# A change to a kernel

A Trainium2 kernel in raw Bass. Each change is traced through the code before it is run; then its result is given, and at the end why.

## The inputs

From the reference program:

~~~python
D_MODEL = 1024
BATCH = 1
SEQ = 512
DEPTH = 1
GRID_W = 64
CTX_LEN = 256
HEAD_DIM = 64
ATTN_HEADS = 8
ATTN_KV_HEADS = 2
GQA_GROUP = ATTN_HEADS // ATTN_KV_HEADS
RET_HEADS = 8
ATTN_WIDTH = ATTN_HEADS * HEAD_DIM
KV_WIDTH = ATTN_KV_HEADS * HEAD_DIM
RET_WIDTH = RET_HEADS * HEAD_DIM
MIX_WIDTH = ATTN_WIDTH + RET_WIDTH
IN_PROJ_WIDTH = ATTN_WIDTH + 2 * KV_WIDTH + 4 * RET_WIDTH
SPLITS = (ATTN_WIDTH, ATTN_WIDTH + KV_WIDTH, ATTN_WIDTH + 2 * KV_WIDTH,
          ATTN_WIDTH + 2 * KV_WIDTH + RET_WIDTH, ATTN_WIDTH + 2 * KV_WIDTH + 2 * RET_WIDTH,
          ATTN_WIDTH + 2 * KV_WIDTH + 3 * RET_WIDTH)
FFN_HIDDEN = -(-8 * D_MODEL // (3 * 256)) * 256
N_MOD = 6
QBLOCK = 128
RET_CHUNK = 128
ROPE_BASE = 10000.0
ATTN_SCALE = HEAD_DIM ** -0.5
EPS = 1e-6
N_MIXERS = 2
N_HY_LAYERS = (DEPTH + N_MIXERS - 1) // N_MIXERS
N_ML_LAYERS = DEPTH // N_MIXERS
SHORT_W = 3
HY_EMB_BANDS = 16
HY_EMB_DIM = 1 + 2 * HY_EMB_BANDS
HY_FILTER_WIDTH = 64
ML_HEADS = 4
def setup_inputs(seed=0):
    out = dict(first_inputs(seed))
    for name, value in second_inputs(seed + 1).items():
        if name != "x":
            out[name + "_2"] = value
    return out
def setup_inputs(seed=0):
    import zlib
    import numpy as np
    out = dict(_drawn_inputs(seed))
    spreads = {}
    factors = {'g_post_mix': 3.685,
     'g_pre_ffn': 2.929,
     'g_post_ffn': 3.753,
     'q_norm_g': 8.0,
     'k_norm_g': 8.0,
     'mod_b_2': 3.708,
     'norm_g_2': 8.0,
     'final_g_2': 19.845,
     'hy_b_in_2': 8.0,
     'hy_sc_b_2': 8.0,
     'hy_f_b1_2': 8.0,
     'hy_f_b2_2': 8.0,
     'hy_f_b3_2': 7.363,
     'hy_freq_2': 8.0,
     'hy_b_out_2': 200.0,
     'ffn_conv_b_2': 58.98}
    for name, (base, spread) in spreads.items():
        noise = np.random.default_rng([zlib.crc32(name.encode()), seed]).standard_normal(out[name].shape)
        drawn = base * np.exp(spread * noise) if base else spread * noise
        out[name] = jnp.asarray(drawn.astype(out[name].dtype))
    for name, factor in factors.items():
        out[name] = (out[name] * factor).astype(out[name].dtype)
    return out
~~~

## The kernel

This version passes the check below. Parts that the changes do not touch are left out, as marked.

~~~python
from contextlib import ExitStack
import numpy as np
import concourse.bass as bass
from concourse import mybir
F32 = mybir.dt.float32
F32R = mybir.dt.float32r
ALU = mybir.AluOpType
ACT = mybir.ActivationFunctionType
P = 128
D = 1024
KT = D // P
L = 512
# ... lines 13 to 60 left out
PHASES = [("mod_a", 4, U1, False), ("w_in", 22, U1, True), ("mod_b", MOD_B, U1, False),
          ("w_out", 8, U1, True), ("ffn_in", 2 * FT, U1, True), ("ffn_out", 16, U2, True),
          ("hy_in", 24, U1, True), ("hy_out", 8, U1, True), ("up", 2 * FT, U1, True), ("down", 16, U2, True)]
# ... lines 64 to 87 left out
def build(nc, xT, ctxT, cols, mats, w, rope, rdist, crow, mod_x, mod_c, posT, fw, fwout, decay, fwd, inv, out):
    def sb(name, at, shape, dt=F32):
        return nc.alloc_sbuf_tensor_at(name, shape, dt, offset=BASE + at)
    with ExitStack() as stack:
# ... lines 92 to 136 left out
        KR = sb("KR", o_r + 38 * K, [P, NPAIR, LA])
# ... lines 138 to 140 left out
        VT = sb("VT", o_t, [P, 2, LA])
# ... lines 142 to 146 left out
        S = sb("S", o_r, [P, 2, 4, NPAIR, P])
# ... lines 148 to 187 left out
        zN = sb("zN", o_r, [P, 4, 512])
# ... lines 189 to 197 left out
        PS = stack.enter_context(nc.psum_tensor("PS", [P, 8, 512], F32))
# ... lines 199 to 256 left out
        k_h, k_hp, k_col, k_f, k_e, k_k = (sem("k_h"), sem("k_hp"), sem("k_col"), sem("k_f"), sem("k_e"),
                                           sem("k_k"))
        k_w, k_max = sem("k_w"), sem("k_max")
        y_b, y_c, y_z, z_tr, z_n, z_f, z_e, z_b, z_y = (
            sem("y_b"), sem("y_c"), sem("y_z"), sem("z_tr"), sem("z_n"), sem("z_f"), sem("z_e"), sem("z_b"),
            sem("z_y"))
        i_mm, i_ev, i_val, i_hi, i_h = sem("i_mm"), sem("i_ev"), sem("i_val"), sem("i_hi"), sem("i_h")
# ... lines 264 to 343 left out
        def _(sp):
# ... lines 345 to 431 left out
            for i in range(8):
                load_static("hy_out", i)
# ... lines 434 to 439 left out
        def split_hi(act, name, i, r=None):
            o, g, n = ORD[name] + i, START[name] + i, WIDTH[name]
            k = 0 if r is None else r
            act.wait_ge(wload[g % RAW], k * 16 + 16 * (g // RAW + 1))
            if o >= 2:
                act.wait_ge(w_done, k * RAW + (o - 1))
            nc.scalar.activation(wsp[:, o % 2, 0, 0:n], wraw[:, g % RAW, 0:n], ACT.Copy).then_inc(w_hi, 1)
        def split_lo(dve, name, i, r=None):
            o, g, n = ORD[name] + i, START[name] + i, WIDTH[name]
            k = 0 if r is None else r
            dve.wait_ge(w_hi, k * RAW + (o + 1))
            nc.vector.tensor_tensor(wsp[:, o % 2, 1, 0:n], wraw[:, g % RAW, 0:n],
                                    wsp[:, o % 2, 0, 0:n].bitcast(F32), ALU.subtract).then_inc(w_lo, 1)
# ... lines 453 to 464 left out
        def _(pe):
# ... lines 466 to 484 left out
            def filter_tile(j):
                c, t, b = j // 4, j % 4, filter_bank(j)
                par, mt = t // 2, t % 2
# ... lines 488 to 491 left out
                for d in range(2):
# ... lines 493 to 495 left out
                    else:
                        mm = nc.tensor.matmul(PS[:, b + d, :], feat[:, mt * 256 + par:(mt + 1) * 256:2],
# ... lines 498 to 518 left out
            def aux(n):
                if n < NV:
# ... lines 521 to 525 left out
                    for t in range(LA // P):
                        dst = PS[:, 6 + t // 4, (t % 4) * P:(t % 4 + 1) * P]
                        if n == 0:
                            tr = nc.tensor.transpose(dst, VT[:, n % 2, t * P:(t + 1) * P], ident[:, :])
                        else:
                            tr = nc.tensor.matmul(dst, VT[:, n % 2, t * P:(t + 1) * P], centre[:, :], start=True,
                                                  stop=True)
                    tr.then_inc(v_tr, 1)
# ... lines 534 to 547 left out
            def key_transposes(i):
# ... lines 549 to 554 left out
                for t in range(NPAIR):
                    tr = nc.tensor.transpose(PS[:, 2, t * P:(t + 1) * P], KR[:, t, j * P:(j + 1) * P],
                                             ident[:, :])
                tr.then_inc(k_tr, 1)
# ... lines 559 to 746 left out
                        pe.wait_ge(w_lo, i * 4 + (ORD[name] + u + 1))
                        if not first:
                            free, base = (free_a, base_a) if u % 2 == 0 else (free_b, base_b)
                            pe.wait_ge(free, i * 2 + (base + u // 2 - 1))
                        split_matmuls(pe, ORD[name] + u, PS[:, u, :], H, range(KT), 0, True, True,
                                      (n_h, normed) if first and u == 0 else None).then_inc(w_done, 1)
                four(0, True)
                with pe.Fori(1, FT // 2) as i:
                    four(i, False)
            def down(name, base_h, free, base):
                def four(i, first, i_last=False):
                    for u in range(4):
                        pe.wait_ge(w_lo, i * 4 + (ORD[name] + u + 1))
                        if not first and u % 2 == 0:
                            pe.wait_ge(free, i * 2 + (base + u // 2 - 1))
                        if name == "ffn_out" and i_last and u == 3:
                            filter_tile(0)
                            filter_tile(1)
                        k0 = u % 2 * FH
                        split_matmuls(pe, ORD[name] + u, PS[:, u // 2, :], hid, range(k0, k0 + FH), k0, u % 2 == 0,
                                      u % 2 == 1, (h_lo, base_h) if first and u < 2 else None).then_inc(w_done, 1)
                four(0, True)
                with pe.Fori(1, 3) as i:
                    four(i, False)
                four(3, False, True)
            pairs("ffn_in", 2 * KT, h_sl, 0, h_val, 0)
            down("ffn_out", 0, n_y, KT)
            total(4)
            def spectrum_part(a, cos_src, sin_src, c, f, b0):
                src = cos_src if a % 2 == 0 else sin_src
                for mt in range(2):
                    mm = nc.tensor.matmul(PS[:, b0 + a, :], fwdt[:, a, mt, f * P:(f + 1) * P],
                                          src[:, (a // 2) * 2 + mt, c * 512:(c + 1) * 512], start=mt == 0,
                                          stop=mt == 1)
                if cos_src is not sin_src and a == 1 and f == 0:
                    for mt in range(2):
                        mm = nc.tensor.matmul(PS[0:1, b0 + a, :], fwdt[:, a, mt, 0:1],
                                              cos_src[:, mt, c * 512:(c + 1) * 512], start=mt == 0, stop=mt == 1)
                return mm
            def filter_spectrum(k, parts):
                for a in parts:
                    if k:
                        pe.wait_ge(k_e, 4 * (k - 1) + a + 1)
                    spectrum_part(a, HP, HM, k // 2, k % 2, 0).then_inc(k_f, 1)
            filter_tile(2)
            filter_tile(3)
            filter_tile(4)
            pe.wait_ge(s_fwd, 16)
            pe.wait_ge(n_y, 2 * KT)
            pe.wait_ge(k_hp, 4)
            filter_spectrum(0, (0,))
            squares_total(5, range(0, 1))
            filter_spectrum(0, (1,))
            squares_total(5, range(1, 3))
            filter_tile(5)
            filter_spectrum(0, (2,))
            squares_total(5, range(3, 5))
            filter_spectrum(0, (3,))
            squares_total(5, range(5, KT))
            filter_tile(6)
            filter_spectrum(1, range(4))
            filter_tile(7)
            pe.wait_ge(k_hp, 8)
            filter_spectrum(2, range(4))
            filter_spectrum(3, range(4))
            def filter_sums():
                pe.wait_ge(k_sum, 2)
                for j in range(KT):
                    mm = nc.tensor.matmul(PS[:, 7, j:j + 1], absum[:, j * P:(j + 1) * P], ones[:, 0:1],
                                          start=True, stop=True)
                mm.then_inc(k_col, 1)
            def hy_unit(n):
                pe.wait_ge(w_lo, ORD["hy_in"] + n + 1)
                if n == 0:
                    pe.wait_ge(k_e, 14)
                elif n >= 2:
                    pe.wait_ge(y_b, n - 1)
# ... lines 824 to 840 stand in the diff
                        pe.wait_ge(z_n, 4 * (k // 2 + 1))
                        if k:
                            pe.wait_ge(z_b, k)
                        else:
                            pe.wait_ge(k_inv, 1)
                    spectrum_part(a, zN, zN, 0, k % 2, 4).then_inc(z_f, 1)
            for n in range(24):
                hy_unit(n)
                if n == 7:
                    filter_sums()
                elif n == 8:
                    z_transposes(0)
                elif n == 9:
                    z_spectrum(0, (0, 1))
                elif n == 10:
                    z_spectrum(0, (2, 3))
                elif n == 12:
                    z_spectrum(1, (0, 1))
                elif n == 13:
                    z_spectrum(1, (2, 3))
                elif n == 16:
                    z_transposes(1)
                elif n == 17:
                    z_spectrum(2, (0, 1))
                elif n == 18:
                    z_spectrum(2, (2, 3))
                elif n == 20:
                    z_spectrum(3, (0, 1))
                elif n == 21:
                    z_spectrum(3, (2, 3))
            pe.wait_ge(s_inv, 16)
            for j in range(KT):
                if j % 4 == 0:
                    pe.wait_ge(z_y, j // 2 + 2)
                    if j == 0:
                        pe.wait_ge(z_n, 8)
                    else:
                        pe.wait_ge(z_b, 4)
                elif j == 2:
                    pe.wait_ge(y_b, 24)
                for par in range(2):
                    for n in range(4):
                        a, f = 2 * par + n // 2, n % 2
                        mm = nc.tensor.matmul(PS[:, inverse_bank(j), par * 256:(par + 1) * 256],
                                              KS[:, j // 4, f, a, (j % 4) * P:(j % 4 + 1) * P], invt[:, a, f, :],
                                              start=n == 0, stop=n == 3)
                mm.then_inc(i_mm, 1)
            for n in range(8):
# ... lines 889 to 894 stand in the diff
            pairs("up", 4 * KT, h_cv, 0, h_val, FT)
            down("down", FT, n_x, 3 * KT)
            total(7)
        @block.scalar
        def _(act):
            own = Own(act, s_act)
            SC = nc.scalar
            def root(k):
                SC.preload_act_table_set("natural_log_exp_and_others")
                if k in PE_SUMS:
                    act.wait_ge(n_acc, acc_base(k + 1))
                else:
                    act.wait_ge(n_ss, totals(k))
                if k >= 2:
                    last_tile(act, k - 1)
                SC.activation(rtmp[:, :], PS[:, 6, :], ACT.Ln, bias=col("eps")).then_inc(n_rt, 1)
                act.wait_ge(n_rt, k + 1)
                SC.activation(rstd[:, :], rtmp[:, :], ACT.Exp, scale=-0.5).then_inc(n_rs, 1)
            def square(q, src, n=L):
                if q >= 2:
                    act.wait_ge(n_acc, acc_base(q // KT) + q % KT - 1)
                SC.activation(sqb[:, q % 2, 0:n], src, ACT.Square).then_inc(n_sq, 1)
            def high(k, kt, dst, shift, n=L):
                wait_tile(act, k, kt)
                SC.activation(dst, tb[:, (k * KT + kt) % 4, 0:n], ACT.Identity, bias=shift).then_inc(n_hi, 1)
            def mod_col(chunk, kt, which=0):
                a = DER["mod"] + 2 * (KT * chunk + kt) + which
                return dert[:, a:a + 1]
            def mod2_col(chunk, kt):
                return der("mod2", KT * chunk + kt)
            act.wait_ge(s_cols, 16)
            SC.activation(der("silu_c", 0, 3 * KT), col("c", 0, 3 * KT), ACT.Silu).then_inc(silu_c, 1)
            act.wait_ge(s_crow, 32)
            for v in range(2):
                SC.activation(crow_t[:, v, :], crow_t[:, v, :], ACT.Silu).then_inc(crow_on, 1)
            SC.activation(der("lg_f", 0, 8), col("dec_f", 0, 8), ACT.Exp).then_inc(m_lg, 1)
            SC.activation(der("lg_b", 0, 8), col("dec_b", 0, 8), ACT.Exp).then_inc(m_lg, 1)
            SC.activation(der("lg_p", 0, 8), col("dec_p", 0, 8), ACT.Exp).then_inc(m_lg, 1)
            act.wait_ge(s_x, 32)
            for kt in range(KT):
                square(kt, X[:, kt, :])
            act.wait_ge(s_xc, 16)
            for kt in range(KT):
                square(KT + kt, Xc[:, kt, :], LC)
            SC.preload_act_table_set("natural_log_exp_and_others")
            act.wait_ge(n_acc, KT)
            SC.activation(rtmp[:, :], PS[:, 6, :], ACT.Ln, bias=col("eps")).then_inc(n_rt, 1)
            act.wait_ge(n_acc, 2 * KT)
            SC.activation(accc[:, :], PS[:, 5, 0:LC], ACT.Ln, bias=col("eps")).then_inc(n_rt, 1)
            act.wait_ge(n_rt, 1)
            act.wait_ge(n_rt, 2)
            SC.activation(rstd[:, :], rtmp[:, :], ACT.Exp, scale=-0.5).then_inc(n_rs, 1)
            SC.activation(rstdc[:, :], accc[:, :], ACT.Exp, scale=-0.5).then_inc(n_rs, 1)
            act.wait_ge(m_arg, 1)
            SC.activation(der("kd", 0, 32), der("kd", 0, 32), ACT.Exp).then_inc(r_kd, 1)
            SC.activation(der("gam", 0, 8), der("lg_p", 0, 8), ACT.Exp, scale=float(P)).then_inc(r_kd, 1)
            split_hi(act, "w_in", 0)
            split_hi(act, "w_in", 1)
            for kt in range(KT):
                high(0, kt, H[:, 0, kt, :], mod_col(0, kt))
            for kt in range(KT):
                high(1, kt, Hc[:, 0, kt, :], mod_col(0, kt, 1), LC)
            def filter_sine(l):
                act.wait_ge(f_arg, l + 1)
                SC.activation((fh if l < 2 else feat)[:, :], fa[:, :], ACT.Sin).then_inc(f_sin, 1)
            def root_of_head(m):
                if not normed_head(m):
                    return
                act.wait_ge(q_ss, 1 if m == NV else m - NQA + 2)
                if m == NV:
                    own(SC.activation(RT[:, L:LA], PS[:, 6, 0:LC], ACT.Ln, bias=col("eps")))
                else:
                    act.wait_ge(q_done, rope_count(m))
                own(SC.activation(RT[:, 0:L], PS[:, 5, :], ACT.Ln, bias=col("eps")))
                w_ = LA if m == NV else L
                SC.activation(RT[:, 0:w_], RT[:, 0:w_], ACT.Exp, scale=-0.5).then_inc(q_rt, 1)
            for n in range(22):
                act.wait_ge(w_done, ORD["w_in"] + n + 1)
                if n + 2 < 22:
                    split_hi(act, "w_in", n + 2)
# ... lines 975 to 978 left out
                if n < NV:
                    if n >= 2:
                        act.wait_ge(v_tr, n - 1)
                    own(SC.activation(VT[:, n % 2, 0:L], lat, ACT.Copy))
                    SC.activation(VT[:, n % 2, L:LA], ctx, ACT.Copy).then_inc(q_ev, 1)
# ... lines 984 to 990 left out
                if normed_head(n):
                    g = col("k_g") if n == NV else col("q_g")
                    own(SC.activation(SQ[:, 0:L], lat, ACT.Square))
                    if n == NV:
                        own(SC.activation(SQ[:, L:LA], ctx, ACT.Square))
                        own(SC.activation(RU[:, n % 2, L:LA], ctx, ACT.Copy, scale=g))
                    SC.activation(RU[:, n % 2, 0:L], lat, ACT.Copy, scale=g).then_inc(q_ev, 1)
                elif n < NG:
                    own(SC.activation(KR[:, n - 6, L:LA], ctx, ACT.Copy, scale=HD**-0.5))
                    SC.activation(RU[:, n % 2, 0:L], lat, ACT.Copy, scale=HD**-0.5).then_inc(q_ev, 1)
                elif n < NQA:
                    SC.activation(G[:, n - NG, :], lat, ACT.Silu).then_inc(q_ev, 1)
                else:
                    SC.activation(RU[:, n % 2, 0:L], lat, ACT.Copy).then_inc(q_ev, 1)
# ... lines 1005 to 1015 left out
                elif n in (18, 19):
# ... lines 1017 to 1019 left out
                    SC.activation(Kst[own_rows, e, :], KA[own_rows, :], ACT.Copy).then_inc(a_kh, 1)
                elif n == 20:
                    for e in range(2):
                        own_rows, _ = head_rows(e)
                        SC.activation(K2[own_rows, e, :], KA[own_rows, :], ACT.Copy).then_inc(a_kh, 1)
            def query_high(t):
# ... lines 1026 to 1031 left out
                for e in range(2):
                    own_rows, _ = head_rows(e)
                    SC.activation(q_high(t, e)[own_rows, :], QA[own_rows, t, :], ACT.Copy).then_inc(a_qh, 1)
            def ret_out(t):
# ... lines 1036 to 1039 left out
                SC.activation(QR[:, t, :], out_bank(t), ACT.Copy).then_inc(r_o, 1)
# ... lines 1041 to 1046 left out
            def gn_high(t):
                act.wait_ge(g_val, t + 1)
                SC.activation(H[:, 0, 4 + t, :], G[:, t, :], ACT.Copy).then_inc(g_hi, 1)
            def shift_high(h):
# ... lines 1051 to 1053 left out
                SC.activation(q_low(t, e)[other, :], PS[other, 4, :], ACT.Copy).then_inc(a_mh, 1)
# ... lines 1055 to 1068 left out
            def att_high(t):
                act.wait_ge(a_o, 2 * (t + 1))
                SC.activation(H[:, 0, t, :], R[:, t % 2, :], ACT.Copy).then_inc(a_h, 1)
# ... lines 1072 to 1089 left out
            for h in range(8):
# ... lines 1091 to 1104 left out
                if h == 7:
                    split_hi(act, "w_out", 0)
# ... lines 1107 to 1112 left out
                else:
                    split_hi(act, "w_out", 1)
            inverse_sum(7)
            att_high(3)
            for n in range(8):
                act.wait_ge(w_done, ORD["w_out"] + n + 1)
                if n + 2 < 8:
                    split_hi(act, "w_out", n + 2)
                square(2 * KT + n, PS[:, n % 2, :])
                SC.activation(Ym[:, n, :], PS[:, n % 2, :], ACT.Copy).then_inc(n_y, 1)
            split_hi(act, "ffn_in", 0)
# ... lines 1124 to 1128 left out
            split_hi(act, "ffn_in", 1)
            for kt in range(KT):
                high(3, kt, H[:, 0, kt, :], mod_col(3, kt))
            act.wait_ge(s_crow, 48)
            SC.activation(crow_t[:, 1, :], crow_t[:, 1, :], ACT.Silu).then_inc(crow_on, 1)
            def ffn_four(i, first, last):
                for u in range(4):
                    act.wait_ge(w_done, i * 4 + (ORD["ffn_in"] + u + 1))
                    if not (last and u >= 2):
                        split_hi(act, "ffn_in", u + 2, i)
                    else:
                        split_hi(act, "ffn_out", u - 2)
                    j = u // 2
                    if u % 2 == 0:
                        if not first or u == 2:
                            act.wait_ge(h_val, i * 2 + j)
                        SC.activation(sl[:, j, :], PS[:, u, :], ACT.Silu).then_inc(h_sl, 1)
                    else:
                        act.wait_ge(h_val, i * 2 + (j + 1))
                        SC.activation(hid[:, 0, i * 2 + j, :], hv[:, j, :], ACT.Copy).then_inc(h_hi, 1)
            ffn_four(0, True, False)
            with act.Fori(1, FT // 2 - 1) as i:
                ffn_four(i, False, False)
            ffn_four(FT // 2 - 1, False, True)
            def down_four(i, last):
                for u in range(4):
                    act.wait_ge(w_done, i * 4 + (ORD["ffn_out"] + u + 1))
                    if not (last and u >= 2):
                        split_hi(act, "ffn_out", u + 2, i)
                    j = u // 2
                    if u % 2:
                        act.wait_ge(n_acc, i * 2 + (acc_base(4) + j - 1))
                        SC.activation(sqb[:, j, :], PS[:, j, :], ACT.Square).then_inc(n_sq, 1)
                        SC.activation(Y[:, i * 2 + j, :], PS[:, j, :], ACT.Copy).then_inc(n_y, 1)
            act.wait_ge(h_lo, FT)
            with act.Fori(0, 3) as i:
                down_four(i, False)
            down_four(3, True)
            split_hi(act, "hy_in", 0)
            act.wait_ge(m_rd, MOD_B + MOD_C)
            root(4)
            def squares(kts):
                for kt in kts:
                    act.wait_ge(n_x, KT + kt + 1)
                    square(5 * KT + kt, X[:, kt, :])
            def spectrum_out(k, parts=range(4)):
                if k >= 2:
                    act.wait_ge(k_k, k - 1)
                for a in parts:
                    act.wait_ge(k_f, 4 * k + a + 1)
                    SC.activation(kE[:, k % 2, a, :], PS[:, a, :], ACT.Copy).then_inc(k_e, 1)
            def highs(kts):
                for kt in kts:
                    high(5, kt, H[:, 0, kt, :], mod2_col(0, kt))
            def absolute(c):
                cs = slice(c * 512, (c + 1) * 512)
                SC.activation(HP[:, :, cs], HP[:, :, cs], ACT.Abs)
                SC.activation(HM[:, :, cs], HM[:, :, cs], ACT.Abs).then_inc(k_abs, 1)
            squares(range(0, 3))
            squares(range(3, 5))
            spectrum_out(0, (0, 1))
            squares(range(5, 7))
            spectrum_out(0, (2,))
            squares(range(7, KT))
            spectrum_out(0, (3,))
            root(5)
            split_hi(act, "hy_in", 1)
            highs(range(0, 2))
            highs(range(2, 4))
            spectrum_out(1, (0, 1))
            highs(range(4, 6))
            spectrum_out(1, (2, 3))
            highs(range(6, KT))
            spectrum_out(2)
            spectrum_out(3)
            absolute(0)
            act.wait_ge(y_c, 1)
            def hy_unit(n):
# ... lines 1207 to 1212 stand in the diff
                if 2 <= n < 18:
                    act.wait_ge(y_z, n // 2)
                SC.activation(ca[:, n % 2, :], PS[:, n % 2, :], ACT.Identity, bias=der("mx", n),
                              scale=col("hy_sc_w", 3 * n + 1)).then_inc(y_b, 1)
            def z_tokens(c):
                if c:
# ... lines 1219 to 1225 stand in the diff
                for a in range(2):
                    act.wait_ge(z_f, 4 * k + a + 1)
                    SC.activation(zE[:, a, :], PS[:, 4 + a, :], ACT.Copy).then_inc(z_e, 1)
            for n in range(24):
                hy_unit(n)
                if n == 1:
                    absolute(1)
                elif n == 8:
                    act.wait_ge(k_max, 2)
                    act.wait_ge(k_k, 4)
                    z_tokens(0)
                elif n == 9:
                    z_even(0)
                elif n == 12:
                    z_even(1)
                elif n == 16:
                    z_tokens(1)
                elif n == 17:
                    z_even(2)
                elif n == 20:
                    z_even(3)
            act.wait_ge(y_c, 25)
            def inv_high(j):
                act.wait_ge(i_val, j + 1)
                SC.activation(H[:, 0, j, :], yv[:, j % 2, :], ACT.Copy).then_inc(i_hi, 1)
            for j in range(KT):
                act.wait_ge(i_mm, j + 1)
                if j >= 2:
                    act.wait_ge(i_val, j - 1)
                SC.activation(yt[:, j % 2, :].rearrange("p (m r) -> p r m", r=2),
                              PS[:, inverse_bank(j), :].rearrange("p (r m) -> p r m", r=2), ACT.Copy,
                              scale=der("inv_norm", j)).then_inc(i_ev, 1)
# ... lines 1258 to 1265 stand in the diff
                    split_hi(act, "hy_out", n + 2)
                if n >= 2:
                    act.wait_ge(n_x, 2 * KT + n - 1)
                SC.activation(hyt[:, n % 2, :], PS[:, n % 2, :], ACT.Identity, bias=der("p_hy", n),
                              scale=dert[:, DER["mod2"] + 2 * KT + n:DER["mod2"] + 2 * KT + n + 1]).then_inc(o_ev, 1)
                if n:
                    act.wait_ge(n_x, 2 * KT + n)
                    square(6 * KT + n - 1, X[:, n - 1, :])
            act.wait_ge(n_x, 3 * KT)
            square(7 * KT - 1, X[:, KT - 1, :])
            split_hi(act, "up", 0)
            root(6)
            split_hi(act, "up", 1)
            for kt in range(KT):
                high(6, kt, H[:, 0, kt, :], mod2_col(3, kt))
            def up_high(i, j):
                act.wait_ge(h_val, i * 2 + (FT + j + 1))
                SC.activation(hid[:, 0, i * 2 + j, :], hv[:, j % 2, :], ACT.Copy).then_inc(h_hi, 1)
            def up_four(i, first, last):
                for u in range(4):
                    act.wait_ge(w_done, i * 4 + (ORD["up"] + u + 1))
                    j = u // 2
                    if u % 2 == 0:
                        SC.activation(der("taps", 9 * j, 9), colt[:, bass.ds(i * 18 + (COL["conv_w"] + 9 * j), 9)],
                                      ACT.Copy).then_inc(h_tp, 1)
                        SC.activation(cva[:, j, :, :].rearrange("p a b -> p (a b)"), PS[:, u, :], ACT.Copy,
                                      scale=colt[:, bass.ds(i * 18 + (COL["conv_w"] + 9 * j + 4), 1)]).then_inc(h_ct, 1)
                    if not (last and u >= 2):
                        split_hi(act, "up", u + 2, i)
                    else:
                        split_hi(act, "down", u - 2)
                    if u % 2 == 0:
                        if not (first and u == 0):
                            up_high(i, j - 1)
                    else:
                        act.wait_ge(h_cv, i * 2 + (j + 1))
                        act.wait_ge(h_val, i * 2 + (FT + j - 1))
                        SC.activation(sl[:, j, :], cva[:, j, :, :].rearrange("p a b -> p (a b)"), ACT.Silu,
                                      bias=colt[:, bass.ds(i * 2 + (COL["conv_b"] + j), 1)]).then_inc(h_sl, 1)
            up_four(0, True, False)
            with act.Fori(1, FT // 2 - 1) as i:
                up_four(i, False, False)
            up_four(FT // 2 - 1, False, True)
            up_high(FT // 2 - 1, 1)
            act.wait_ge(h_lo, 2 * FT)
            def last_four(i, last):
                for u in range(4):
                    act.wait_ge(w_done, i * 4 + (ORD["down"] + u + 1))
                    if not (last and u >= 2):
                        split_hi(act, "down", u + 2, i)
                    j = u // 2
                    if u % 2:
                        act.wait_ge(n_x, i * 2 + (3 * KT + j + 1))
                        act.wait_ge(n_acc, i * 2 + (acc_base(7) + j - 1))
                        SC.activation(sqb[:, j, :], X[:, i * 2 + j, :], ACT.Square).then_inc(n_sq, 1)
            with act.Fori(0, 3) as i:
                last_four(i, False)
            last_four(3, True)
            root(7)
        @block.gpsimd
        def _(pool):
            own = Own(pool, s_pool)
            PL = nc.gpsimd
            def sums(k, n=L, kts=range(KT)):
                for kt in kts:
                    if kt == KT - 1 and k in LAST_ON_PE:
                        continue
                    q = k * KT + kt
                    pool.wait_ge(n_sq, q + 1)
                    if kt == 0:
                        if k > 2:
                            pool.wait_ge(n_ss, totals(k - 1))
                        PL.tensor_copy(acc_of(k), sqb[:, q % 2, 0:n]).then_inc(n_acc, 1)
                    else:
                        pool.wait_ge(n_acc, acc_base(k) + kt)
                        PL.tensor_tensor(acc_of(k), acc_of(k), sqb[:, q % 2, 0:n], ALU.add).then_inc(n_acc, 1)
            def abs_sum(c):
                cs = slice(c * 512, (c + 1) * 512)
                pool.wait_ge(k_max, c + 1)
                pool.wait_ge(y_z, 1 + c)
# ... lines 1346 to 1386 left out
        def _(dve):
# ... lines 1388 to 1469 left out
            split_lo(dve, "w_in", 0)
            lows(0, 0, H, lambda kt: mod_col(0, kt), X, "a_mix")
            scaled(1, Xc, "a_ctx", (0, 1, 2, 3), LC)
            split_lo(dve, "w_in", 1)
# ... lines 1474 to 1525 left out
            for n in range(23):
                if n + 2 < 22:
                    split_lo(dve, "w_in", n + 2)
# ... lines 1529 to 1717 left out
            split_lo(dve, "w_out", 0)
            split_lo(dve, "w_out", 1)
# ... lines 1720 to 1725 left out
            for n in range(2, 8):
                split_lo(dve, "w_out", n)
            split_lo(dve, "ffn_in", 0)
# ... lines 1729 to 1732 left out
            split_lo(dve, "ffn_in", 1)
            lows(3, 2 * KT, H, lambda kt: mod_col(3, kt), X, "a_ffn", range(5, KT))
            def ffn_four(i, first, last):
                for u in range(4):
                    if not (last and u >= 2):
                        split_lo(dve, "ffn_in", u + 2, i)
                    else:
                        split_lo(dve, "ffn_out", u - 2)
# ... lines 1741 to 1766 left out
            for i in range(4):
                for u in range(4):
                    if i * 4 + u < 14:
                        split_lo(dve, "ffn_out", u + 2, i)
# ... lines 1771 to 1795 left out
            def filter_spectra(k):
                c, f = k // 2, k % 2
                ke = kE[:, k % 2, :, :]
                dve.wait_ge(k_e, 4 * (k + 1))
# ... lines 1800 to 1811 left out
            split_lo(dve, "hy_in", 0)
# ... lines 1813 to 1818 left out
            split_lo(dve, "hy_in", 1)
# ... lines 1820 to 1827 left out
            def hy_unit(n):
                if n + 2 < 24:
                    split_lo(dve, "hy_in", n + 2)
# ... lines 1831 to 1833 left out
                stt(part if n < 16 else X0[:, n - 16, :], cb_[:, n % 2, 2:L + 2], col("hy_sc_w", 3 * n + 2),
                    part).then_inc(y_c, 1)
                if n < 16 and n % 2:
                    dve.wait_ge(y_c, n + 2)
                    VE.tensor_tensor(Z[:, n // 2, :], ca[:, 0, :], ca[:, 1, :], ALU.mult).then_inc(y_z, 1)
            def z_sums(k):
                dve.wait_ge(z_e, 2 * (k + 1))
                dve.wait_ge(z_f, 4 * (k + 1))
                for part in range(2):
                    VE.tensor_tensor(zs[:, part, :], zE[:, part, :], PS[:, 6 + part, :], ALU.add)
                VE.tensor_tensor(zs[:, 2, :], zE[:, 0, :], PS[:, 6, :], ALU.subtract)
                VE.tensor_tensor(zs[:, 3, :], zE[:, 1, :], PS[:, 7, :], ALU.subtract).then_inc(z_b, 1)
                dve.wait_ge(z_b, k + 1)
            def z_row(k):
                kk = KS[:, k // 2, 0, :, :]
                S_z, W_z, S_k, W_k = zs[0:1, 1, :], zs[0:1, 3, :], kk[0:1, 1, :], kk[0:1, 3, :]
                VE.tensor_tensor(row[0:1, :], S_z, W_k, ALU.mult)
                VE.tensor_tensor(zp[0][0:1, :], W_z, S_k, ALU.mult)
                VE.tensor_tensor(row[32:33, :], S_z, S_k, ALU.mult)
                own(VE.tensor_tensor(zp[0][32:33, :], W_z, W_k, ALU.mult))
                VE.tensor_tensor(row[0:1, :], row[0:1, :], zp[0][0:1, :], ALU.add)
                own(VE.tensor_tensor(row[32:33, :], row[32:33, :], zp[0][32:33, :], ALU.subtract))
            def z_products(k, d):
                f = k % 2
                kk = KS[:, k // 2, f, :, :]
                z_re, z_im, k_re, k_im = zs[:, 2 * d, :], zs[:, 2 * d + 1, :], kk[:, 2 * d, :], kk[:, 2 * d + 1, :]
                re, im = zp[2 * d][:, :], zp[2 * d + 1][:, :]
                VE.tensor_tensor(re, z_re, k_re, ALU.mult)
                own(stt(im, z_im, 1.0 if f else col("not_first"), k_im, ALU.mult, ALU.mult))
                VE.tensor_tensor(re, re, im, ALU.subtract)
                VE.tensor_tensor(z_re, z_re, k_im, ALU.mult)
                own(VE.tensor_tensor(z_im, z_im, k_re, ALU.mult))
                own(VE.tensor_tensor(z_re, z_re, z_im, ALU.add))
            def z_final(k):
                f = k % 2
                kk = KS[:, k // 2, f, :, :]
                VE.tensor_tensor(kk[:, 0, :], zp[0][:, :], zp[2][:, :], ALU.add)
                VE.tensor_tensor(kk[:, 2, :], zp[0][:, :], zp[2][:, :], ALU.subtract)
                VE.tensor_tensor(kk[:, 1, :], zs[:, 0, :], zs[:, 2, :], ALU.add)
                ins = VE.tensor_tensor(kk[:, 3, :], zs[:, 0, :], zs[:, 2, :], ALU.subtract)
                if f == 0:
                    own(ins)
                    VE.tensor_copy(kk[0:1, 1, :], row[0:1, :])
                    ins = VE.tensor_copy(kk[0:1, 3, :], row[32:33, :])
                ins.then_inc(z_y, 1)
                dve.wait_ge(z_y, k + 1)
            for n in range(24):
                hy_unit(n)
                if n == 1:
                    magnitudes(0)
                elif n == 3:
                    magnitudes(1)
                elif n == 8:
                    dve.wait_ge(k_col, 1)
                    VE.reciprocal(der("inv_norm", 0, KT), PS[:, 7, 0:KT]).then_inc(k_inv, 1)
                elif n == 10:
                    z_sums(0)
                elif n == 11:
                    z_row(0)
                elif n == 12:
                    z_products(0, 0)
                elif n == 13:
                    z_products(0, 1)
                elif n == 14:
                    z_final(0)
                    z_sums(1)
                elif n == 15:
                    z_products(1, 0)
                elif n == 16:
                    z_products(1, 1)
                elif n == 17:
                    z_final(1)
                elif n == 18:
                    z_sums(2)
                elif n == 19:
                    z_row(2)
                elif n == 20:
# ... lines 1911 to 1923 stand in the diff
                                 ALU.subtract).then_inc(i_h, 1)
            for j in range(KT):
                dve.wait_ge(i_ev, j + 1)
                own(stt(yt[:, j % 2, :], Z[:, j, :], col("hy_bias", j), yt[:, j % 2, :]))
                if j >= 2:
                    dve.wait_ge(i_h, j - 1)
                VE.tensor_tensor(yv[:, j % 2, :], yt[:, j % 2, :], X0[:, j, :], ALU.mult).then_inc(i_val, 1)
# ... lines 1931 to 1937 stand in the diff
                    split_lo(dve, "hy_out", n + 2)
                dve.wait_ge(o_ev, n + 1)
                VE.tensor_tensor(X[:, n, :], X[:, n, :], hyt[:, n % 2, :], ALU.add).then_inc(n_x, 1)
            split_lo(dve, "up", 0)
            scaled(6, X, "a_ffn2", (0, 1, 2, 3))
            lows(6, 4 * KT, H, lambda kt: mod2_col(3, kt), X, "a_ffn2", range(0, 5))
            split_lo(dve, "up", 1)
            lows(6, 4 * KT, H, lambda kt: mod2_col(3, kt), X, "a_ffn2", range(5, KT))
            def up_low(i, j):
                dve.wait_ge(h_hi, i * 2 + (FT + j + 1))
                VE.tensor_tensor(hid[:, 1, i * 2 + j, :], hv[:, j % 2, :], hid[:, 0, i * 2 + j, :].bitcast(F32),
                                 ALU.subtract).then_inc(h_lo, 1)
            def up_four(i, first, last):
                for u in range(4):
                    if not (last and u >= 2):
                        split_lo(dve, "up", u + 2, i)
                    else:
                        split_lo(dve, "down", u - 2)
                    j = u // 2
                    if u % 2 == 0:
                        dve.wait_ge(h_tp, i * 2 + (j + 1))
                        dve.wait_ge(h_ct, i * 2 + (j + 1))
                        gate = PS[:, u, :].rearrange("p (a b) -> p a b", b=GRID_W)
                        for tap in SIDE_TAPS:
                            (ty, tx), (fy, fx) = shifted(tap)
                            ins = stt(cva[:, j, ty, tx], gate[:, fy, fx], der("taps", 9 * j + tap), cva[:, j, ty, tx])
                            if tap != SIDE_TAPS[-1]:
                                own(ins)
                        ins.then_inc(h_cv, 1)
                        if not (first and u == 0):
                            up_low(i, j - 1)
                    else:
                        dve.wait_ge(w_done, i * 4 + (ORD["up"] + u + 1))
                        dve.wait_ge(h_sl, i * 2 + (FT + j + 1))
                        dve.wait_ge(h_lo, i * 2 + (FT + j - 1))
                        VE.tensor_tensor(hv[:, j, :], PS[:, u, :], sl[:, j, :], ALU.mult).then_inc(h_val, 1)
            own.enter(0, 2 * (len(SIDE_TAPS) - 1))
            up_four(0, True, False)
            with dve.Fori(1, FT // 2 - 1) as i:
                own.repeat(i)
                up_four(i, False, False)
            own.leave(FT // 2 - 1)
            up_four(FT // 2 - 1, False, True)
            up_low(FT // 2 - 1, 1)
            def last_four(i, last):
                for u in range(4):
                    if not (last and u >= 2):
                        split_lo(dve, "down", u + 2, i)
                    j = u // 2
                    if u % 2:
                        dve.wait_ge(w_done, i * 4 + (ORD["down"] + u + 1))
                        stt(X[:, i * 2 + j, :], PS[:, j, :],
                            dert[:, bass.ds(i * 2 + (DER["mod2"] + 5 * KT + j), 1)],
                            X[:, i * 2 + j, :]).then_inc(n_x, 1)
            with dve.Fori(0, 3) as i:
                last_four(i, False)
            last_four(3, True)
            dve.wait_ge(n_rs, 8)
            for kt in range(KT):
                stt(Y[:, kt, :], X[:, kt, :], col("g_final", kt), rstd[:, :], ALU.mult, ALU.mult).then_inc(n_fin, 1)
def tables():
    f32 = np.float32
    m = np.zeros((4, P, P), f32)
    m[0] = 1.0 / D
    i = np.arange(P)
    m[1] = (i[:, None] // HD == i[None, :] // HD) / f32(HD)
    m[2] = i[:, None] == (i[None, :] // HD) * HD + (i[None, :] + HALF) % HD
    m[3] = np.eye(P)
    n_freq = HD // 4
    inv_freq = (f32(10000.0) ** (-np.arange(n_freq, dtype=f32) / f32(n_freq))).astype(f32)
    tok = np.arange(L)
    ang = np.concatenate([(tok // GRID_W).astype(f32)[:, None] * inv_freq, (tok % GRID_W).astype(f32)[:, None] * inv_freq],
                         axis=1).T
    ang = np.tile(ang, (4, 1))
    sign = np.where(i % HD < HALF, -1.0, 1.0).astype(f32)[:, None]
    rope = np.stack([np.cos(ang), np.sin(ang) * sign], 1).astype(f32)
# ... lines 2014 to 2022 left out
    tokens = [np.arange(256 * mt, 256 * mt + 256)[par::2] for par in range(2) for mt in range(2)]
# ... lines 2024 to 2051 left out
def kernel(**a):
# ... lines 2053 to 2070 left out
    weights = dict(
        mod_a=first[:RAW], mod_b=rows[:MOD_B], w_in=units(w_in, order),
        w_out=units(w_out), ffn_in=units(a["w_ffn_in"][0], pair_order), ffn_out=half_units(a["w_ffn_out"][0]),
        hy_in=units(a["hy_w_in_2"][0], hy_order), hy_out=units(a["hy_w_out_2"][0]),
# ... lines 2075 to 2119 left out
~~~

## The check

Each version is built for the chip and then run in the instruction-level simulator with its race detector on. The run must end, and the outputs must be finite and agree with the reference within bounds. A version can fail by a data race, a semaphore race, a deadlock, NaN or inf, wrong values, a read of memory that it has not written, or a refusal by the build. The simulator fills memory that was never written with NaN and refuses most reads of bytes that still belong to an earlier tile. The race detector takes semaphore waits and drains, with what follows from them, as order. Queue order serves between TensorE's matmuls and transposes, except in the row-tile case below; on another engine it does not order a compute instruction's write after an earlier compute instruction's read, whatever the distance. It also counts as data races, when nothing orders them, two engines on one PSUM bank and 32-partition quadrant, reads included; two matmuls from different row tiles of one tiling mode into one bank and quadrant; and two Pool instructions in which different Q7 cores both read or both write the same 16 partitions, the cores being counted from each operand's start partition. A wait on an engine's compute instruction covers its earlier compute instructions. Most reads of SBUF or PSUM bytes last written under another tensor's name are refused, padding included.

## Change 1, to the kernel above

~~~diff
--- before.py
+++ after.py
@@ -824,17 +824,19 @@
                 split_matmuls(pe, ORD["hy_in"] + n, PS[:, n % 2, :], H, range(KT), 0, True, True,
                               (n_h, 3 * KT) if n == 0 else None).then_inc(w_done, 1)
             def z_transposes(c):
-                pe.wait_ge(y_z, 4 * (c + 1))
-                for g in range(4 * c, 4 * c + 4):
-                    par, mt = g // 2 % 2, g % 2
-                    if g >= 2:
-                        pe.wait_ge(z_n, g - 1)
-                    else:
-                        pe.wait_ge(k_e, 16)
-                    for j in range(4):
-                        tr = nc.tensor.transpose(PS[:, 2 + g % 2, j * P:(j + 1) * P],
+                if c:
+                    pe.wait_ge(z_n, 4)
+                    pe.wait_ge(z_b, 2)
+                else:
+                    pe.wait_ge(k_e, 16)
+                for j in range(4):
+                    pe.wait_ge(y_z, 4 * c + j + 1)
+                    for g in range(4):
+                        par, mt = g // 2, g % 2
+                        tr = nc.tensor.transpose(PS[:, 2 + g, j * P:(j + 1) * P],
                                                  Z[:, 4 * c + j, mt * 256 + par:(mt + 1) * 256:2], ident[:, :])
-                    tr.then_inc(z_tr, 1)
+                        if j == 3:
+                            tr.then_inc(z_tr, 1)
             def z_spectrum(k, parts):
                 for a in parts:
                     if a == 0:
@@ -889,6 +891,8 @@
                 pe.wait_ge(w_lo, ORD["hy_out"] + n + 1)
                 if n >= 2:
                     pe.wait_ge(o_ev, n - 1)
+                else:
+                    pe.wait_ge(i_ev, n + 3)
                 split_matmuls(pe, ORD["hy_out"] + n, PS[:, n % 2, :], H, range(KT), 0, True, True,
                               (i_h, 0) if n == 0 else None).then_inc(w_done, 1)
             total(6)
@@ -1207,6 +1211,8 @@
                 act.wait_ge(w_done, ORD["hy_in"] + n + 1)
                 if n + 2 < 24:
                     split_hi(act, "hy_in", n + 2)
+                else:
+                    split_hi(act, "hy_out", n - 22)
                 if n >= 2:
                     act.wait_ge(y_c, n)
                 SC.activation(cb_[:, n % 2, 1:L + 1], PS[:, n % 2, :], ACT.Identity, bias=col("hy_b_in", n))
@@ -1219,7 +1225,7 @@
                     act.wait_ge(z_f, 8)
                 for g in range(4 * c, 4 * c + 4):
                     act.wait_ge(z_tr, g + 1)
-                    SC.activation(zN[:, g % 4, :], PS[:, 2 + g % 2, :], ACT.Copy).then_inc(z_n, 1)
+                    SC.activation(zN[:, g % 4, :], PS[:, 2 + g % 4, :], ACT.Copy).then_inc(z_n, 1)
             def z_even(k):
                 if k:
                     act.wait_ge(z_b, k)
@@ -1258,8 +1264,6 @@
                 if j:
                     inv_high(j - 1)
             inv_high(KT - 1)
-            split_hi(act, "hy_out", 0)
-            split_hi(act, "hy_out", 1)
             for n in range(8):
                 act.wait_ge(w_done, ORD["hy_out"] + n + 1)
                 if n + 2 < 8:
@@ -1911,13 +1915,14 @@
                     z_products(2, 0)
                 elif n == 21:
                     z_products(2, 1)
+                    z_final(2)
                 elif n == 22:
-                    z_final(2)
                     z_sums(3)
                 elif n == 23:
                     z_products(3, 0)
             z_products(3, 1)
             z_final(3)
+            split_lo(dve, "hy_out", 0)
             def inv_low(j):
                 dve.wait_ge(i_hi, j + 1)
                 VE.tensor_tensor(H[:, 1, j, :], yv[:, j % 2, :], H[:, 0, j, :].bitcast(F32),
@@ -1931,7 +1936,6 @@
                 if j:
                     inv_low(j - 1)
             inv_low(KT - 1)
-            split_lo(dve, "hy_out", 0)
             split_lo(dve, "hy_out", 1)
             for n in range(8):
                 if n + 2 < 8:
~~~

### Trace

**Step 1, the hunks.**
- PE `z_transposes`: loops swapped, banks 2+g (2 to 5) in place of 2+g%2. Waits on `z_n`, `z_b`, `k_e` and `y_z` are rearranged, and `z_tr` is raised at j == 3.
- PE `hy_out`: new wait `i_ev >= n + 3` for n = 0, 1.
- ACT `hy_unit`: units 22 and 23 now split `hy_out` 0 and 1 (`wsp`, `wraw`, `w_hi`).
- ACT `z_tokens`: reads bank 2+g%4.
- ACT: the two old `hy_out` splits after `inv_high(KT - 1)` go.
- DVE: `z_final(2)` moves from n = 22 to n = 21 (KS, zs, zp, row, `z_y`). `split_lo("hy_out", 0)` moves before the inverse loop.

**Step 2, counts of the transposes.** For c = 0 each j issues g = 0..3. At j = 3 the four transposes each raise `z_tr`, giving 1, 2, 3, 4 in g order. For c = 1 they give 5 to 8. ACT waits `z_tr >= g + 1`: g = 0 reads bank 2, g = 3 bank 5, g = 4 bank 2, g = 7 bank 5. PE writes local g to bank 2+g, so bank and count agree. Matmuls complete in program order on PE, so the count for bank 2 at j = 3 covers j = 0..2 of that bank. While ACT reads bank 2, PE may write banks 3 to 5, which are different banks. par = g//2 for local g equals the old g//2%2, and mt is unchanged because 4c is even. zN slot g%4 therefore gets the same tokens as before.

**Step 3, does interleaving spoil a bank?** Within a bank the four transposes take columns j·128 to (j+1)·128. A `first_mm` clears bits and not data, and nothing here accumulates, as the Trainium skill's PSUM page says of packed transposes. The data of earlier columns stays.

**Step 4, is Z written?** `y_z` rises once per odd n below 16, for Z[:, n//2]. With c = 0, j = 0 PE waits 1 (Z[0]); j = 3 waits 4 (Z[3], DVE unit 7). With c = 1, j = 0 waits 5, and j = 3 waits 8 (unit 15). PE stands after its unit 16, and DVE unit 15 needs PE only up to unit 15 (and 17's split needs `w_done` of 15). No cycle.

**Step 5, banks 2 to 5 at c = 0.** Banks 0 to 3 held the filter spectra. `k_e >= 16` is the last copy of `spectrum_out(3)`, covering banks 2 and 3. Banks 4 and 5 are newly written this early; formerly `z_spectrum(0)` met them first, behind `z_n` 4 and `k_inv` 1. Who could still read them? Filter tiles use `filter_bank(j)`, whose body is left out. PE waited `k_hp >= 8` before `filter_spectrum(2)`, and there are eight tiles, with the HP/HM readers behind that semaphore. `spectrum_out(3)` also waits `k_k >= 2`, which is DVE work after its earlier reads. `root(5)` reads bank 6 and precedes `spectrum_out(1)` on ACT. `filter_sums` writes bank 7, outside 2 to 5. The exact increment of `k_hp` is not printed, but the printed waits form a consistent count.

**Step 6, banks at c = 1.** Bank readers since c = 0 are `z_tokens(0)` on banks 2 to 5 and `z_even(0)`, `z_even(1)` on banks 4 and 5. `z_n >= 4` covers the first. `z_b >= 2` is `z_sums(1)`, which waited `z_e >= 4`, so both `z_even` calls are done. DVE's own PSUM reads are banks 6 and 7. Could `z_b` 2 never come? `z_sums(1)` is DVE n = 14, needing `z_e` 4 (ACT n = 12) and `z_f` 8 (PE n = 13), both before PE's n = 16. ACT at n = 16 waits `z_tr`, and DVE n = 14 needs only ACT up to unit 14. It closes.

**Step 7, the next writers.** `z_spectrum(0, (0, 1))` writes banks 4 and 5 after transposes still read by ACT? At a == 0 it has `pe.wait_ge(z_n, 4 * (k // 2 + 1))`: 4 for k = 0 and 8 for k = 2, so banks 4 and 5 are copied out first. zN reuse: `z_tokens(1)` still waits `z_f` 8, the last read of zN by spectrum 1.

**Step 8, `z_final(2)` at n = 21.** It follows `z_products(2, 1)` directly. The last statement there is `own(VE.tensor_tensor(z_re, z_re, z_im, ALU.add))`; a wait on it covers the unowned subtract into zp[2] and the reads of KS. `row` was owned in `z_row(2)`. Hence kk writes are ordered after those reads. `z_final(2)` ends in `dve.wait_ge(z_y, 3)`, so `z_sums(3)` may overwrite zs afterwards. `z_y` still steps 1 to 4 in order. `hy_unit(22)` touches ca, cb and X0, not these.

**Step 9, early high splits.** Let h = ORD["hy_in"]; then ORD["hy_out"] = h + 24. At n = 22 ACT has waited `w_done >= h + 23`; `split_hi` asks o - 1 = h + 23. At n = 23 it asks h + 24, likewise already waited. The slot wsp[o%2] was last read by unit n, which is complete, and `split_lo` of that unit preceded it through `w_lo`. `w_hi` keeps its order: hy_in 23 at n = 21, then hy_out 0, 1, and 2 onwards in the last loop. No unit is split twice, as the old calls are removed.

Does `wload` arrive? The sync engine's wait ahead of `load_static("hy_out", i)` is left out, so it cannot be checked whether it rests on something after ACT unit 22. Nothing printed shows such a cycle.

**Step 10, early low split.** DVE order of `w_lo` is hy_in 23 (n = 21), hy_out 0 after `z_final(3)`, hy_out 1 after `inv_low(KT - 1)`, then the rest. It waits `w_hi` from ACT unit 22, which needs `y_c` 22 and `w_done`, both earlier. ACT unit 23 then needs `y_c` 23 from DVE unit 22, also earlier.

**Step 11, does an early `w_lo` release PE into a live bank?** PE at `hy_out` 0 writes bank 0 while ACT may still evacuate inverse results. The `i_h` wait for kt 0 only reaches `inv_high(0)`, after the j = 1 evacuation, so `i_ev` 2. The new wait asks 3 and 4. `inverse_bank` is left out, but its guards speak: j = 0 waits `z_n` 8 (banks 2, 3), j = 2 waits `y_b` 24 (banks 0, 1), j = 4 waits `z_b` 4 (banks 4 to 7), and no `i_ev` wait separates reuse, so the eight banks are distinct. Bank 0 with j = 2 needs `i_ev` 3, and bank 1 with j = 3 needs `i_ev` 4: exactly n + 3. ACT reaches j = 3 with `i_val` 2 from DVE, whose `split_lo` does not depend on PE's hy_out. No cycle. H's lows are still gated by `i_h`, and n = 1 follows n = 0.

**Step 12, weighing.** No printed line gives a fault. The riskiest new access is the transposes into banks 4 and 5: `z_b >= 2` with `z_n >= 4` closes them for c = 1, and `k_e` 16 after `k_hp` 8 for c = 0. The bank reuse at `hy_out` is closed by `i_ev >= n + 3`. What remains is the unseen load order and bank maps. The forecast is a pass.

Verdict before the run: it passes the check (chance of passing: 87 in 100).

### Result

The version passed the check.

## Why change 1 passed

A near version failed with a data race:

~~~text
PsumBankConflict: PSUM bank conflict (core 0): PE WRITE(PS) and the earlier Activation READ(PS) both use PSUM bank 0, partitions 0-31, and nothing orders them: the earlier instruction is Activation instruction #536 and engine PE is only synchronized with Activation instructions through #535.
Prior Instruction I-6295 : ACT Activation wait:S[i_val]>=1 out=[dt.float32@yt_154_set:[[1024, 128], [1, 2], [2, 256]]] in=[dt.float32@PS_set:[[4096, 128], [1, 512]], 0, dt.float32@dert_50_set+253:[[358, 128], [1, 1]], 0] func=ActivationFunctionType.Copy  update:S[i_ev]++1
[cut]
~~~

From that version to this one:

~~~diff
--- before.py
+++ after.py
@@ -892,4 +892,6 @@
                 if n >= 2:
                     pe.wait_ge(o_ev, n - 1)
+                else:
+                    pe.wait_ge(i_ev, n + 3)
                 split_matmuls(pe, ORD["hy_out"] + n, PS[:, n % 2, :], H, range(KT), 0, True, True,
                               (i_h, 0) if n == 0 else None).then_inc(w_done, 1)
~~~

The easiest place to break was the early start of `hy_out`. `split_lo(dve, "hy_out", 0)` now runs before the inverse loop, so for n = 0 `w_lo` no longer holds PE until after `inv_low(KT - 1)`. PE may reach `PS[:, n % 2, :]`, bank 0, while ACT still copies inverse results out.

The added `pe.wait_ge(i_ev, n + 3)` keeps it right. The near version lacks only that line. Its message names a PE write and the ACT read I-6295, both on bank 0. The read waits `i_val>=1`, which is `j - 1` for j = 2, and raises `i_ev` to 3. That is n + 3 for n = 0.

Without the line, PE was synchronized only through ACT #535. That is likely `inv_high(0)`, reached through `i_h`, just before the j = 2 copy, #536. For n = 1 the wait asks 4, the copy of j = 3; bank 1 there is inferred, since `inverse_bank` is not printed. That wait is not what orders n = 1: `split_lo(dve, "hy_out", 1)` still follows `inv_low(KT - 1)`, so `w_lo` already holds unit 1 behind every copy. Before the change, `w_lo` followed `inv_low(KT - 1)` and covered every copy.

The rule comes from the check's text and the message: two engines on one bank and quadrant need an order. The PSUM page says the chip raises `PSUM_COLLISION` when they meet. The near version was not run on a chip.

The trace in hindsight. The forecast was right. Step 11 decided it: bank 0 with j = 2 needs `i_ev` 3, exactly what the near message shows.

Step 10 is false in "needs `y_c` 23 from DVE unit 22". `dve.wait_ge(y_c, n + 2)` after unit n shows one increment already there before unit 0, so 23 comes from DVE unit 21. The conclusion of no cycle stands.

Step 5 and the c = 0 claim of step 12 rested on the left-out `filter_bank` and `k_hp` increments. Step 9 left the load order open, and step 11 inferred distinct inverse banks. The pass settles these for the simulator, and the message confirms bank 0 for j = 2.

To carry over. When a weight split moves ahead of a loop whose end used to hold back the next matmuls, find which copy last reads each PSUM bank they write, and check that a wait, direct or through another engine, still covers that very copy.
